# A change to a kernel

A Trainium2 kernel in raw Bass. Each change is traced through the code before it is run; then its result is given, and at the end why.

## The inputs

From the reference program:

~~~python
D_MODEL = 1024
BATCH = 1
SEQ = 1024
DEPTH = 1
DEC_BATCH = 8
DEC_SEQ = 4
PAST_LEN = 4096
PAGE_SIZE = 128
HEAD_DIM = 64
ATT_HEADS = 8
ATT_KV_HEADS = 2
ATT_REP = ATT_HEADS // ATT_KV_HEADS
CMP_BLOCK = 32
CMP_STRIDE = 16
CMP_HIDDEN = 64
SEL_BLOCK = 64
SEL_TOPN = 16
WINDOW = 512
SEL_Q_BLOCK = 64
WIN_Q_BLOCK = 128
N_BUCKETS = 32
MAX_DISTANCE = 128
SSD_HEADS = 8
SSD_HEAD_DIM = 64
SSD_GROUPS = 2
SSD_REP = SSD_HEADS // SSD_GROUPS
SSD_STATE = 64
SSD_CONV = 4
SSD_CHUNK = 128
D_ATT = ATT_HEADS * HEAD_DIM
D_SSD = SSD_HEADS * SSD_HEAD_DIM
D_MIX = D_ATT + D_SSD
D_KV = ATT_KV_HEADS * HEAD_DIM
D_CONV = D_SSD + 2 * SSD_GROUPS * SSD_STATE
D_FF = ((8 * D_MODEL // 3 + 255) // 256) * 256
OFF_KV = D_ATT
OFF_GATE = OFF_KV + 6 * D_KV
OFF_Z = OFF_GATE + 3 * ATT_HEADS
OFF_XBC = OFF_Z + D_SSD
OFF_DT = OFF_XBC + D_CONV
D_IN = OFF_DT + SSD_HEADS
RMS_EPS = 1e-6
SEL_FORCE = 1e30
kernel_name = 'hymba_nsa_ssd_step'
~~~

The reference program's inputs, by name, type and shape:

~~~text
x_prompt: float32 [1, 1024, 1024]
x_sample: float32 [8, 4, 1024]
cache_k_cmp: float32 [1, 320, 128, 2, 64]
cache_v_cmp: float32 [1, 320, 128, 2, 64]
cache_k_sel: float32 [1, 320, 128, 2, 64]
cache_v_sel: float32 [1, 320, 128, 2, 64]
cache_k_win: float32 [1, 8, 512, 2, 64]
cache_v_win: float32 [1, 8, 512, 2, 64]
state_conv: float32 [1, 8, 3, 768]
state_ssm: float32 [1, 8, 8, 64, 64]
page_table: int32 [8, 32]
norm_mix: float32 [1, 1024]
w_in: float32 [1, 1024, 2592]
q_norm: float32 [1, 64]
k_norm: float32 [1, 64]
cmp_pe: float32 [1, 2, 32, 64]
cmp_w1: float32 [1, 2, 32, 64, 64]
cmp_w2: float32 [1, 2, 64, 64]
rel_bias: float32 [32, 8]
conv_w: float32 [1, 4, 768]
conv_b: float32 [1, 768]
dt_bias: float32 [1, 8]
a_log: float32 [1, 8]
d_skip: float32 [1, 8]
ssd_norm: float32 [1, 512]
w_out: float32 [1, 1024, 1024]
norm_ffn: float32 [1, 1024]
w_gate: float32 [1, 1024, 2816]
w_up: float32 [1, 1024, 2816]
w_down: float32 [1, 2816, 1024]
~~~

## The kernel

This version passes the check below. Parts that the changes do not touch are left out, as marked.

~~~python
import math
from collections import deque, namedtuple
from contextlib import ExitStack, contextmanager
import numpy as np
import concourse.bass as bass
from concourse import mybir
from concourse.alu_op_type import AluOpType as ALU
ACT = mybir.ActivationFunctionType
AX = mybir.AxisListType
F32 = mybir.dt.float32
U32 = mybir.dt.uint32
I32 = mybir.dt.int32
P = 128
DM, SEQ, DB, DS, PAST, PAGE = 1024, 1024, 8, 4, 4096, 128
HD, NH, NG, REP = 64, 8, 2, 4
CSTRIDE, CHID, SELB, TOPN, WIN = 16, 64, 64, 15, 512
NBUCK, MAXDIST = 32, 128
DKV = NG * HD
DATT, DSSD, DCONV = NH * HD, 512, 768
# ... lines 20 to 27 left out
NT = SEQ // P
NS = DB * DS
KT = DM // P
TOK = SEQ + NS
# ... lines 32 to 35 left out
HI, LO = 0, 1
# ... lines 37 to 42 left out
    parts = {
        "ident": np.eye(P),
        "eps": np.full((P, 1), EPS),
        "ones": np.ones((P, P)),
        "tri": p[:, None] <= p[None, :],
        "far": np.where(p[None, :] > p[:, None], 0.0, NEG),
# ... lines 49 to 60 left out
    at, out = 0, []
# ... lines 62 to 73 left out
        half = NBUCK // 2
# ... lines 75 to 90 left out
def stage(nc, names):
    with ExitStack() as ctx:
        found = {}
        nums = []
        for name in names.split():
            count = 1
            if "*" in name:
                name, count = name.split("*")
            sems = [ctx.enter_context(nc.semaphore(f"{name}_{i}")) for i in range(int(count))]
            nums += [x.num for x in sems]
            found[name] = sems[0] if count == 1 else sems
        yield named(**found)
        with nc.Block() as block:
            @block.sync
            def _(sp):
                nums.sort()
                first = 0
                for i in range(1, len(nums) + 1):
                    if i == len(nums) or nums[i] != nums[i - 1] + 1:
                        sp.sem_clear(range(nums[first], nums[i - 1] + 1))
                        first = i
class Chain:
    def __init__(self, engine, sem):
        self.engine, self.sem, self.n = engine, sem, 0
    def __call__(self, instruction):
        self.n += 1
# ... lines 117 to 123 stand in the diff
W_RING, X_RING, EV_RING, RAW_RING = 3, 3, 3, 3
PIECE = TOK // 3
CONV, ROWS, ZGATE, NORM, SMALL = "conv", "rows", "z", "norm", "small"
def column_blocks():
# ... lines 128 to 132 left out
    out += [(NORM, 2, kv(2)), (NORM, 4, kv(4))]
    return out + [(NORM, 6 + r, [(r * HD, HD), (REP * HD + r * HD, HD)]) for r in range(REP)]
# ... lines 135 to 141 stand in the diff
    n = NT + 1
    rows = [P] * NT + [NS]
    blocks = column_blocks()
    kind = [x[0] for x in blocks]
# ... lines 146 to 148 left out
    by_act = [kind[b] == CONV for b, p in items]
    taken_before = [sum(1 for x in by_act[:i + 1] if x == by_act[i]) for i in range(N)]
    slot_of = {b: i % EV_RING for i, b in enumerate([b for b in range(len(blocks)) if kind[b] != NORM or blocks[b][1] < 6])}
    norms = [i for i, (b, p) in enumerate(items) if kind[b] == NORM]
    backs = [b for b in range(len(blocks)) if b in slot_of and kind[b] != CONV]
    back_groups = ((0, 4), (4, 8), (8, 9))
    back_at = {b: last_item[b] + (2 if kind[b] == NORM else 1) for b in backs}
# ... lines 156 to 158 left out
    CMP_BLOCKS = (6, 7)
    step = lambda kv, after: last_item[CMP_BLOCKS[kv]] + after
    SECOND_Q = blocks.index((NORM, 7, blocks[-3][2]))
    SOFTPLUS = back_at[kind.index(SMALL)] + 2
    KC_TURN = last_item[FIRST_NORM] + 1
    turn_at = {(0, 0): 3, (0, 1): 4, (1, 1): 5, (2, 0): 6, (2, 1): 7, (3, 1): 8}
    TA, TB, SUMS, SIDE = m.bank[4], m.bank[5], m.bank[6], m.bank[7]
    PROMPT_END = SEQ - 2 * PIECE
    a = Region(nc, m.att_end, m.end)
    ev = a("columns", [P, EV_RING, 3 + TOK])
    raw = a("w_in_raw", [P, RAW_RING, 4, P])
    u = a("u_parts_mix", [P, 2, KT, TOK], F32R)
    wp = a("w_in_parts", [P, W_RING, 2, KT, P], F32R)
    sq = a("squares", [P, 2, PIECE])
# ... lines 173 to 179 stand in the diff
    gains = d_("gains", [P, KT + 2])
    q_gain, k_gain = gains[:, KT:KT + 1], gains[:, KT + 1:KT + 2]
# ... lines 182 to 196 left out
    N_CMP = SEQ // CSTRIDE
# ... lines 198 to 208 left out
    tail = v_("conv_tail", [P, 6, 27])
    q_ = Region(nc, m.qT_start + 2 * SEQ * 4, m.kd_start)
# ... lines 211 to 216 stand in the diff
    dt_parts = [(slice(0, P), slice(0, NT)), (slice(0, NS), slice(NT, NT + 1))]
    raw_of = lambda q: raw_first[:, q, :, :] if q < RAW_RING else raw[:, q % RAW_RING, :, :]
# ... lines 219 to 228 left out
    FIRST_WIN = (SEQ - WIN) // P
    staged = [(b, i) for b in backs for i in range(3) if blocks[b][1] in (0, 1, 2, 4) and kind[b] != ZGATE and kind[b] != SMALL]
    n_stage = {x: k for k, x in enumerate(staged)}
    staged_dmas = [16 * sum(1 for y, (b, i) in enumerate(staged) if y % 2 == k and (blocks[b][1], i) != (4, 0)) for k in range(2)]
    n_back = {(b, i): k for k, (b, i) in enumerate([(b, i) for b in backs for i in range(3)])}
# ... lines 234 to 240 stand in the diff
            return s.first_landed[q] if q < RAW_RING else s.raw_landed[q % RAW_RING]
        def parted(engine, q):
# ... lines 243 to 246 left out
        def taken(engine, i):
            engine.wait_ge(s.taken_a if by_act[i] else s.taken_v, taken_before[i])
        def load_tables(sp):
# ... lines 250 to 254 left out
            sp.dma_start(state[:, :], io.state_conv.rearrange("o b k c -> (o b k) c")).then_inc(s.state_loaded, 16)
# ... lines 256 to 269 left out
        with nc.Block() as block:
            @block.sync
            def _(sp):
# ... lines 273 to 286 left out
                def store_back(b, i):
                    which = blocks[b][1]
                    lo, hi = back_groups[i]
# ... lines 290 to 300 left out
                    if which in (4, 5):
                        lo0, lo, hi = lo, max(lo, FIRST_WIN), hi
                        if hi <= lo:
                            return
                        dst = out_tiles(prompt_out[which])[:, lo - FIRST_WIN:hi - FIRST_WIN, :]
# ... lines 306 to 320 stand in the diff
                        sp.dma_start(flat(dst)[:, 0:WIN - DS, :], flat(old)[:, DS:WIN, :]).then_inc(s.kept, 16)
                def load_compression(kv, j):
# ... lines 323 to 343 left out
                for b in range(W_RING, len(blocks)):
# ... lines 345 to 352 left out
                    if b == 9:
                        sp.wait_ge(s.tail_taken, 2)
                        sp.dma_start(io.p_conv[0, 0, :, :], tail_rows[24:27, :]).then_inc(s.tail_stored, 16)
                        sp.dma_start(io.s_conv.rearrange("o b k c -> (o b k) c"), tail_rows[0:24, :]).then_inc(s.tail_stored, 16)
                        window_caches()
                    done = b - 4
# ... lines 359 to 377 stand in the diff
                                 ).then_inc(s.bias_loaded, 16)
                sp.wait_ge(s.taken_v, taken_before[last_item[SECOND_Q]])
                for q in range(2):
                    double_queries(sp, m, q, 0).then_inc(m.q_first, 16)
                    double_queries(sp, m, q, 0, 1).then_inc(m.q_first, 16)
                flat = lambda o: o.rearrange("o b t g d -> (o b) t (g d)")
                for dst, new in ((io.s_k_win, io.kw_new), (io.s_v_win, io.vw_new)):
                    sp.dma_start(flat(dst)[:, WIN - DS:WIN, :], new.rearrange("(b t) c -> b t c", b=DB)).then_inc(s.kept, 16)
                sp.wait_ge(s.tail_stored, 32)
# ... lines 387 to 389 left out
            def _(pe):
# ... lines 391 to 400 left out
                def product(i, k):
# ... lines 402 to 404 left out
                    if kind[b] == SMALL:
                        for part in (HI, LO):
                            mm = nc.tensor.matmul(bank[0:64, 0:PIECE], w[:, HI, 0:64], u[:, part, k, tokens(p)],
# ... lines 408 to 530 left out
            def _(act):
# ... lines 532 to 552 left out
                def take_conv(i):
# ... lines 554 to 570 left out
                    nc.scalar.activation(m.xc[:, b, 0:SEQ], ev[:, slot_of[b], 0:SEQ], ACT.Identity,
                                         bias=m.convb[:, b:b + 1], scale=m.convw[:, 0, b:b + 1])
# ... lines 573 to 580 left out
                def hide(kv):
                    act.wait_ge(s.added, kv + 1)
                    nc.scalar.activation(hid[:, kv, :, 0:N_CMP - 1], up[:, kv, :, 0:N_CMP - 1], ACT.Silu,
                                         bias=m.cmp_pre[:, kv:kv + 1]).then_inc(s.hidden_done, 1)
                def softplus():
# ... lines 586 to 588 left out
                    nc.scalar.activation(m.alog[:, :], m.alog[:, :], ACT.Exp).then_inc(s.head_decay, 1)
                    for rows_, tiles in dt_parts:
                        nc.scalar.activation(t2[rows_, tiles, :], t2[rows_, tiles, :], ACT.Ln,
                                             bias=c("one")[rows_, :]).then_inc(s.log_ready, 1)
                def square(i):
                    x_ = norms.index(i)
                    act.wait_ge(s.projected, i + 1)
# ... lines 596 to 601 stand in the diff
                    if x_ >= 2:
                        taken(act, norms[x_ - 2])
                    nc.scalar.activation(rs[:, x_ % 2, :], SUMS[:, 0:PIECE], ACT.Sqrt, scale=1.0 / HD, bias=c("eps")).then_inc(s.rooted, 1)
                def copy_back(b, i):
                    k = n_back[b, i]
                    lo, hi = back_groups[i]
# ... lines 608 to 656 left out
                for i, (b, p) in enumerate(items):
# ... lines 658 to 668 left out
                    if b == FIRST_NORM and p == 0:
                        nc.scalar.activation(st[:, 2:4], st[:, 0:2], ACT.Sqrt, scale=1.0 / HD,
                                             bias=c("eps")[0:N_CMP, :]).then_inc(s.kc_root, 1)
# ... lines 672 to 675 left out
                    for b2 in range(W_RING, len(blocks)):
                        if last_item[b2 - W_RING] == i:
                            w_hi(b2, 0)
                            w_hi(b2, 1)
# ... lines 680 to 685 stand in the diff
                        b2 = i - SOFTPLUS - 2
                        act.wait_ge(s.conv_done, 2 * (b2 + 1))
                        nc.scalar.activation(m.xc[:, b2, :], m.xc[:, b2, :], ACT.Silu).then_inc(s.silu_done, 1)
                roots(N - 1)
            @block.gpsimd
            def _(pool):
                def w_lo(b):
                    width = sum(y[1] for y in blocks[b][2])
                    for half in range(2):
# ... lines 695 to 699 left out
                        nc.gpsimd.tensor_tensor(low, raw_of(q)[:, :, 0:width],
                                                wp[:, b % W_RING, HI, 4 * half:4 * half + 4, 0:width].bitcast(F32),
                                                ALU.subtract).then_inc(s.w_ready, 1)
# ... lines 703 to 719 left out
            def _(dve):
# ... lines 721 to 801 left out
                def norm_kc():
                    dve.wait_ge(s.kc_root, 1)
                    dve.wait_ge(m.params_in, 16 * N_PARAMS)
# ... lines 805 to 809 left out
                def take_kc():
# ... lines 811 to 816 stand in the diff
                    for rows_, tiles in dt_parts:
# ... lines 818 to 894 left out
                for i, (b, p) in enumerate(items):
# ... lines 896 to 918 left out
                    if b == FIRST_NORM and p == 1:
# ... lines 920 to 925 stand in the diff
def place_compression(nc, m):
    sb = Region(nc, m.work_end, m.mix_start)
# ... lines 928 to 931 left out
def by_head_pair(ap):
# ... lines 933 to 939 stand in the diff
    xe = sb("x_to_end", [P, 2, DSSD])
    xes = sb("x_to_end_s", [NS, DSSD])
# ... lines 942 to 950 left out
    sums = sb("dta_sums", [P, 3, NT, 8])
# ... lines 952 to 962 left out
    XT, SIDE, SEG0, TURN, Y, YO, ST = 0, 1, 2, 4, 5, 6, 7
    rows = [NS] + [P] * NT
# ... lines 965 to 977 left out
    with stage(nc, "padded zeroed db_ready sums_ready sums_taken ex_ready s0_turned s0_taken cm_ready cpad_ready diag_ready bm_ready "
# ... lines 979 to 981 left out
        with nc.Block() as block:
# ... lines 983 to 1174 left out
            def _(dve):
# ... lines 1176 to 1266 left out
                def finish(i):
                    for g in range(NG):
                        part = out(i)[:, 256 * g:256 * (g + 1)]
# ... lines 1270 to 1297 left out
SUBS = PAGE // CSTRIDE
CW = CSTRIDE * DKV
# ... lines 1300 to 1321 stand in the diff
                [(WINB, t + 1 - win_tiles(t) + k, k * P, P) for k in range(win_tiles(t))] + [(CMP, 0, CC, cmp_keys(t))])
    def fills(u):
        x = tiles(u)
        return [x[i:i + 2] for i in range(0, len(x), 2)]
# ... lines 1326 to 1344 stand in the diff
            @block.sync
            def _(sp):
                def load_sample_compression():
                    for kv in range(2):
                        for j in range(2):
                            src = io.cmp_w1[0, kv, 16 * j:16 * (j + 1), :, :].rearrange("(q s) d h -> (s d) q h", s=2)
                            sp.dma_start(w.w1[:, kv, :, j, :], src).then_inc(s.cmp_loaded, 16)
                        sp.dma_start(w.w2[:, kv, :], io.cmp_w2[0, kv, :, :]).then_inc(s.cmp_loaded, 16)
                def gates_by_row():
                    sp.wait_ge(s.gates_out, 16)
                    for b in range(DB):
                        for g in range(NG):
                            src = bass.AP(io.gate_dram.tensor, b * DS * 3 * NH + g * 3 * REP, [[3 * NH, DS], [3, REP], [1, 3]])
                            p0 = (b % B4) * 32 + g * 16
                            sp.dma_start(m.gate_rows[p0:p0 + 16, b // B4, :], src).then_inc(s.gates_in, 16)
                def sample_bias_tables(p0):
                    for q in range(DS):
                        sp.dma_start(m.srow[p0 + q * REP:p0 + (q + 1) * REP, :],
                                     bass.AP(m.bias_dram.tensor, (p0 // 16) % NG * REP * BCOPIES * BIASW + 127 - q,
                                             [[BCOPIES * BIASW, REP], [1, 132]])).then_inc(s.tables, 16)
# ... lines 1365 to 1389 stand in the diff
                sp.wait_ge(s.gates_in, 16 * DB * NG)
                sp.wait_ge(s.cmp_loaded, 16 * 6)
            @block.tensor
# ... lines 1393 to 1419 stand in the diff
                    F = first_fill[v] + f
                    if F >= 3:
                        copied(pe, F - 3)
                    for k, (br, _, col, width) in enumerate(fills(v)[f]):
                        pe.wait_ge(s.scaled, 2 * v + (1 if br == SEL else 2))
# ... lines 1425 to 1428 left out
                    x.then_inc(s.turned, 1)
                def weigh(v, f):
# ... lines 1431 to 1446 stand in the diff
                            scores(u, i)
# ... lines 1448 to 1465 stand in the diff
                    parts.append((dst[0:widths[-1], whole, :, :], src[0:widths[-1], whole, :, :]))
# ... lines 1467 to 1475 stand in the diff
                    t, g, rp = units[u]
                    n, branch, r = 4 * u + i, i // 2, i % 2
# ... lines 1478 to 1489 stand in the diff
                    x.then_inc(s.exp_done, 1)
                for u in range(U + BEHIND):
                    for i in range(4):
                        if u >= BEHIND:
                            for f in share(u - BEHIND, i):
                                if by_act[first_fill[u - BEHIND] + f]:
                                    copy(act, u - BEHIND, f)
                        if u < U:
# ... lines 1498 to 1504 stand in the diff
                    for r in range(2):
                        p = psel[:, u % RING_P, r, 0:(t + 1) * P]
                        x = nc.gpsimd.tensor_scalar(p, p, scale[:, u, r, SEL:SEL + 1], gate(r, SEL), ALU.mult, ALU.mult)
                    x.then_inc(s.scaled, 1)
                    pool.wait_ge(s.rated, 2 * u + 2)
# ... lines 1510 to 1512 left out
                    x.then_inc(s.scaled, 1)
            @block.vector
            def _(dve):
                chain = Chain(dve, s.dve_c)
                def add_bias(u, i):
# ... lines 1518 to 1538 stand in the diff
                    return chain(x)
                def prepare(u, i):
                    t, g, rp = units[u]
# ... lines 1542 to 1552 stand in the diff
                                                    ALU.min)
                    x.then_inc(s.prepared, 1)
                def rate(u, part):
                    dve.wait_ge(s.exp_done, 4 * u + 2 * part + 2)
                    brs = slice(SEL, SEL + 1) if part == 0 else slice(CMP, WINB + 1, WINB - CMP)
                    sc = scale[:, u, :, brs]
                    chain(nc.vector.tensor_scalar(sc, sums[:, u, :, brs], 1e-30, None, ALU.max))
# ... lines 1560 to 1586 stand in the diff
HW_ = CSTRIDE * DKV // 2
def sample_order():
    comp = lambda u, qs=range(8): [("comp", u, q) for q in qs]
    keys = lambda hb, js=range(8): [("keys", hb, j, b) for j in js for b in range(B4)]
# ... lines 1591 to 1593 left out
    fills = []
# ... lines 1595 to 1632 left out
    at = {fill: f for f, fill in enumerate(order)}
# ... lines 1634 to 1640 left out
        kind = order[f][0]
# ... lines 1642 to 1819 left out
                def weigh(f, hb, i):
                    copied(pe, f)
                    if hb and i == 0:
                        pe.wait_ge(s.o_ready, 1)
                    if i < 8 and i % 2 == 0:
                        for b in range(B4):
                            chunk_here(pe, ("values", hb, i // 4, i % 4 // 2, b))
                    if i == 8:
                        pe.wait_ge(s.masked, hb + 1)
                        pe.wait_ge(s.win_v_in, 48 * (hb + 1))
                    pt = w.fill[:, f % SLOTS, :].rearrange("p (k q) -> p k q", k=4)
                    for k in range(4):
                        n = 4 * i + k
                        rows = P if n < 38 else DS
                        bank, col = (7, 0) if n < 32 or n == 39 else (6, 0) if n < 34 else (6, P)
                        for b in range(B4):
                            mm = nc.tensor.matmul(m.bank[bank][32 * b:32 * b + 32, col:col + P],
                                                  pt[0:rows, k, 32 * b:32 * b + 32], value(hb, b, n),
                                                  start=n in (0, 32, 34), stop=n in (39, 33, 38))
                    mm.then_inc(s.used, 1)
# ... lines 1840 to 2107 left out
    sb = Region(nc, m.sample_end, m.work_end)
# ... lines 2109 to 2111 left out
    w.fill = sb("turned", [P, SLOTS, 512])
# ... lines 2113 to 2132 left out
    w.rows = sb("half_rows", [P, 2, 2 * DB], U32)
# ... lines 2134 to 2149 left out
    raw = nc.alloc_sbuf_tensor_at("w_out_raw", [P, KT, DM], F32, offset=m.base_end)
# ... lines 2151 to 2157 left out
    rows = [P] * NT + [NS]
# ... lines 2159 to 2313 left out
FT = DFF // P
QUARTER = TOK // 4
PRODUCTS = (1, 3, 5, 4, 2, 6, 7)
# ... lines 2317 to 2334 left out
        for part in (HI, LO):
# ... lines 2336 to 2339 left out
    for k, (i, part) in enumerate(rest):
# ... lines 2341 to 2357 left out
    raw = [m.gate_raw, up_raw]
    wp, w_whole = {}, {}
    for n in range(14):
        region = mid if n < 11 else top
# ... lines 2362 to 2368 left out
    pairs = FT // 2
    last = pairs - 1
    banks = ({1: 0, 3: 1, 5: 2, 4: 3, 2: 4, 6: 5, 7: 6}, {1: 7, 3: 2, 5: 0, 4: 3, 2: 1, 6: 4, 7: 5})
    needs = ({1: 10, 3: 11, 5: 14, 4: 13, 2: 15, 6: 16, 7: 8}, {1: 3, 3: 10, 5: 11, 4: 13, 2: 14, 6: 11, 7: 15})
    bank = lambda tg, i: m.bank[banks[tg][i]][:, 0:QUARTER]
# ... lines 2374 to 2595 left out
def stage_ffn_down(nc, io, m):
    NC, GR, RG, RR = 512, 2, 4, G_RING
    NGR = FT // GR
    N = 2 * NGR
    sb = Region(nc, m.w_down_at, m.end)
# ... lines 2601 to 2767 left out
class Region:
    def __init__(self, nc, start, end):
        self.nc, self.at, self.end = nc, start, end
    def __call__(self, name, shape, dtype=F32):
        size = int(np.prod(shape[1:])) * (2 if dtype == mybir.dt.bfloat16 else 4)
        t = self.nc.alloc_sbuf_tensor_at(name, list(shape), dtype, offset=self.at)
        self.at += -(-size // 32) * 32
        assert self.at <= self.end, (name, self.at, self.end)
        return t
class Memory:
    def __init__(self, nc):
        self.psum = nc.alloc_psum_tensor("banks", [P, 8 * 512], F32)
        self.bank = [self.psum[:, i * 512:(i + 1) * 512] for i in range(8)]
        start, end = -(-nc.sbuf_base // 32) * 32, nc.sbuf_usable_end // 32 * 32
        self.base_start = start
        sb = Region(nc, start, end)
# ... lines 2784 to 2791 left out
        self.rows = sb("rows", [P, 2 * DB], U32)
# ... lines 2793 to 2800 left out
        self.kwTs = sb("kwTs", [P, NS])
# ... lines 2802 to 2808 stand in the diff
        self.z_start = sb.at
        self.z = sb("z", [P, NT + 1, DSSD])
        self.z_end = sb.at
        self.xc = sb("conv_out", [P, 6, TOK])
# ... lines 2813 to 2819 stand in the diff
        self.att_end = sb.at
# ... lines 2821 to 2828 stand in the diff
        return self.consts[:, a:b]
# ... lines 2830 to 2836 stand in the diff
            m.g_stored, m.g_landed, m.w_landed = several("g_stored", 2), several("g_landed", G_RING), several("w_landed", FT)
# ... lines 2838 to 2874 left out
~~~

## The check

Each version is built for the chip and then run in the instruction-level simulator with its race detector on. The run must end, and the outputs must be finite and agree with the reference within bounds. A version can fail by a data race, a semaphore race, a deadlock, NaN or inf, wrong values, a read of memory that it has not written, or a refusal by the build. The simulator fills memory that was never written with NaN and refuses most reads of bytes that still belong to an earlier tile. The race detector takes semaphore waits and drains, with what follows from them, as order. Queue order serves between TensorE's matmuls and transposes, except in the row-tile case below; on another engine it does not order a compute instruction's write after an earlier compute instruction's read, whatever the distance. It also counts as data races, when nothing orders them, two engines on one PSUM bank and 32-partition quadrant, reads included; two matmuls from different row tiles of one tiling mode into one bank and quadrant; and two Pool instructions in which different Q7 cores both read or both write the same 16 partitions, the cores being counted from each operand's start partition. A wait on an engine's compute instruction covers its earlier compute instructions. Most reads of SBUF or PSUM bytes last written under another tensor's name are refused, padding included.

## Change 1, to the kernel above

~~~diff
--- before.py
+++ after.py
@@ -117,7 +117,7 @@
         instruction.then_inc(self.sem, 1)
         self.engine.wait_ge(self.sem, self.n)
         return instruction
-Q_SLOTS = 4
+Q_RAW, Q_UNITS = 2, 4
 BCOPIES = 16
 T_ORDER = (1, 3, 5, 7, 6, 4, 2, 0)
 Q_PAIRS = [(t, g) for t in T_ORDER for g in range(NG)]
@@ -135,7 +135,7 @@
 def double_queries(sp, m, n, rp, half=0):
     t, g = Q_PAIRS[n]
     heads = slice(2 * rp, 2 * rp + 2)
-    return sp.dma_start(m.qd[64 * half:64 * half + 64, n % Q_SLOTS, heads, :],
+    return sp.dma_start(m.qd[64 * half:64 * half + 64, n % Q_RAW, heads, :],
                         m.qT[64 * g:64 * g + 64, heads, t * P:(t + 1) * P])
 def stage_project(nc, io, m):
     c = m.c
@@ -173,7 +173,7 @@
     rs = a("head_rstd", [P, 2, PIECE])
     early = Region(nc, m.att_end, m.end)
     m.bias = early("bias", [P, NH, 256])
-    m.qd = early("q_twice", [P, Q_SLOTS, REP, P])
+    m.qd = early("q_twice", [P, Q_RAW, REP, P])
     m.prompt_att_start = early.at
     d_ = Region(nc, m.sample_end, m.z_start)
     ss = d_("x_stats", [P, 8])
@@ -211,6 +211,7 @@
     first = Region(nc, m.qT_start, m.qT_start + 2 * SEQ * 4)
     raw_first = first("w_in_first", [P, RAW_RING, 4, P])
     kc = first("kc_tok", [N_CMP, DKV])
+    low_kc = first("kc_low", [P, NG, N_CMP])
     st = first("kc_stats", [N_CMP, 4])
     t1 = first("dt_low", [P, NT + 1, 8])
     t2 = first("dt_exp", [P, NT + 1, 8])
@@ -234,7 +235,7 @@
     with stage(nc, "x_loaded*3 raw_landed*3 first_landed*3 w_first w_hi w_ready x_root x_scaled x_turned u_whole u_hi u_ready projected taken_a "
                    "taken_v squared summed rooted turned_back copied_back stored*2 stored_v kept consts_in rest_in gains_in gains_turned gains_ready warmed pages_in "
                    "filled bias_mm bias_row bias_stored page_float page_row padded tapped conv_done silu_done "
-                   "state_loaded state_turned state_taken tail_kept tail_turned tail_taken tail_stored keys_done small_folded "
+                   "state_loaded state_turned state_taken tail_kept tail_turned tail_taken tail_stored keys_done keys_hi keys_split small_folded "
                    "w1_loaded w2_loaded pe_loaded pe_put cmp_summed shifted added hidden_done projected_cmp taken_cmp kc_stats "
                    "kc_root kc_normed kc_turned low_ready log_ready head_decay bias_loaded act_c dve_c") as s:
         def landed(q):
@@ -306,15 +307,6 @@
                     else:
                         dst = out_tiles(prompt_out[which])[:, lo:hi, :]
                     sp.dma_start(dst, src[:, lo:hi, :] if which in (3, 5) else stage_rows[:, 0:hi - lo, :]).then_inc(sem, 16)
-                def double_keys(br, b):
-                    sp.wait_ge(s.keys_done, br + 1)
-                    if br == 0:
-                        sp.wait_ge(s.cmp_summed, 2)
-                    src = ev[:, slot_of[b], 3:3 + SEQ]
-                    for g in range(NG):
-                        for half in range(2):
-                            sp.dma_start(m.kd[64 * half:64 * half + 64, br, g, :], src[64 * g:64 * g + 64, :]
-                                         ).then_inc(m.keys_in, 16)
                 def window_caches():
                     flat = lambda o: o.rearrange("o b t g d -> (o b) t (g d)")
                     for dst, old in ((io.s_k_win, io.cache_k_win), (io.s_v_win, io.cache_v_win)):
@@ -359,19 +351,15 @@
                     if done in slot_of and kind[done] in (ROWS, NORM):
                         for i in range(3):
                             store_back(done, i)
-                    if kind[done] == NORM and done in slot_of:
-                        double_keys(blocks[done][1] // 2 - 1, done)
                 for done in range(len(blocks) - 4, len(blocks)):
                     if done in slot_of and kind[done] in (ROWS, NORM):
                         for i in range(3):
                             store_back(done, i)
-                    if kind[done] == NORM and done in slot_of:
-                        double_keys(blocks[done][1] // 2 - 1, done)
                 for k in range(2):
                     sp.wait_ge(s.stored[k], staged_dmas[k])
                 sp.wait_ge(s.stored_v, 16 * 5)
-                sp.wait_ge(m.keys_in, 16 * 8)
                 sp.wait_ge(s.bias_stored, 16)
+                sp.wait_ge(s.keys_split, 2 * 2)
                 for p0 in range(0, P, BCOPIES):
                     sp.dma_start(m.bias[p0:p0 + BCOPIES, :, :],
                                  bass.AP(m.bias_dram.tensor, 127 - p0, [[BIASW - 1, BCOPIES], [BCOPIES * BIASW, NH], [1, 256]])
@@ -596,6 +584,14 @@
                     if x_ >= 2:
                         act.wait_ge(s.summed, x_ - 1)
                     nc.scalar.activation(sq[:, x_ % 2, :], m.bank[i % 4][:, 0:PIECE], ACT.Square).then_inc(s.squared, 1)
+                def keys_hi(b):
+                    br, src = blocks[b][1] // 2 - 1, ev[:, slot_of[b], 3:3 + SEQ]
+                    act.wait_ge(s.keys_done, br + 1)
+                    if br == 0:
+                        act.wait_ge(s.cmp_summed, 2)
+                    nc.scalar.activation(m.kd[0:64, br, 0, :], src[0:64, :], ACT.Copy)
+                    nc.scalar.activation(m.kd[64:P, br, 1, :], src[64:P, :], ACT.Copy).then_inc(s.keys_hi, 1)
+                    nc.scalar.activation(m.kd[0:64, br, 1, :], src[64:P, :], ACT.Copy).then_inc(s.keys_split, 1)
                 def roots(i):
                     x_ = norms.index(i)
                     act.wait_ge(s.summed, x_ + 1)
@@ -680,6 +676,8 @@
                     for b2 in backs:
                         if back_at[b2] <= i < back_at[b2] + 3:
                             copy_back(b2, i - back_at[b2])
+                        if kind[b2] == NORM and i == back_at[b2] + 3:
+                            keys_hi(b2)
                     if i == SOFTPLUS:
                         softplus()
                     if SOFTPLUS + 2 <= i < SOFTPLUS + 8:
@@ -811,6 +809,16 @@
                     dve.wait_ge(s.kc_turned, 1)
                     nc.vector.tensor_copy(m.kcd[0:64, 0, :], SIDE[0:64, 0:N_CMP])
                     nc.vector.tensor_copy(m.kcd[0:64, 1, :], SIDE[64:P, 0:N_CMP])
+                    nc.vector.tensor_copy(m.kcd[64:P, 0, :], SIDE[0:64, 0:N_CMP])
+                    chain(nc.vector.tensor_copy(m.kcd[64:P, 1, :], SIDE[64:P, 0:N_CMP]))
+                    nc.vector.tensor_copy(low_kc[64:P, 0, :], SIDE[0:64, 0:N_CMP])
+                    chain(nc.vector.tensor_copy(low_kc[64:P, 1, :], SIDE[64:P, 0:N_CMP]))
+                    nc.vector.tensor_tensor(m.kcd[64:P, :, :], low_kc[64:P, :, :], m.kcd[64:P, :, :].bitcast(F32), ALU.subtract)
+                def keys_lo(b):
+                    br, src = blocks[b][1] // 2 - 1, ev[:, slot_of[b], 3:3 + SEQ]
+                    dve.wait_ge(s.keys_hi, br + 1)
+                    nc.vector.tensor_tensor(m.kd[64:P, br, 0, :], src[0:64, :], m.kd[0:64, br, 0, :].bitcast(F32), ALU.subtract)
+                    nc.vector.tensor_tensor(m.kd[64:P, br, 1, :], src[64:P, :], m.kd[64:P, br, 1, :].bitcast(F32), ALU.subtract).then_inc(s.keys_split, 1)
                 def low_steps():
                     dve.wait_ge(s.copied_back, n_back[kind.index(SMALL), 2] + 1)
                     dve.wait_ge(m.params_in, 16 * N_PARAMS)
@@ -920,6 +928,9 @@
                         norm_kc()
                     if i == KC_TURN + 1:
                         take_kc()
+                    for b2 in backs:
+                        if kind[b2] == NORM and i == back_at[b2] + 3:
+                            keys_lo(b2)
                     if i - 1 in norms:
                         normed(i - 1)
                 normed(N - 1)
@@ -933,7 +944,7 @@
     return ap.rearrange("o b (i h) p n -> (h p) (o b) i n", h=2)
 def stage_ssd(nc, io, m):
     c = m.c
-    sb = Region(nc, m.qT_start, m.work_end - 2048)
+    sb = Region(nc, m.qT_start, m.work_end)
     td = sb("dt_steps", [P, 2, 8, P])
     seg = sb("seg", [P, 2, 8, P])
     xdt = sb("xdt", [P, 2, DSSD])
@@ -1300,22 +1311,29 @@
 def stage_prompt_attention(nc, io, m):
     c = m.c
     assert SEQ // SELB <= 16
-    sb = Region(nc, m.prompt_att_start, m.work_end - 2048)
+    sb = Region(nc, m.prompt_att_start, m.work_end)
     BEHIND, RING_P = 2, 3
     psel = sb("p_sel", [P, RING_P, 2, SEQ])
     pwc = sb("p_win_cmp", [P, RING_P, 2, 704])
-    SLOTS_P = 4
-    pt = sb("p_T", [P, SLOTS_P, 2, 2, P])
+    SLOTS_P = 8
+    pt = sb("p_T", [P, 4, 2, 2, P])
+    qs = sb("q_parts", [P, Q_UNITS, 2, 2, P], F32R)
     U = NT * NG * 2
     negmax = sb("neg_max", [P, U, 2, 3])
     sums = sb("row_sums", [P, U, 2, 3])
     scale = sb("row_scale", [P, U, 2, 3])
-    QS, qd, pairs = Q_SLOTS, m.qd, Q_PAIRS
+    qd, pairs = m.qd, Q_PAIRS
     CMP, SEL, WINB = 0, 1, 2
     CC = 640
     units = [(t, g, rp) for t, g in pairs for rp in range(2)]
     win_tiles = lambda t: min(t, 4) + 1
     cmp_keys = lambda t: 8 * t + 7
+    keys_of = lambda t, branch: (t + 1) * P if branch == 0 else win_tiles(t) * P
+    def pt_slot(F):
+        x = F % SLOTS_P
+        if x < 4:
+            return pt[:, x, :, :, :]
+        return m.mix[:, 2 * (x - 4):2 * (x - 4) + 2, 3 * 256:DM].rearrange("p k (r q) -> p k r q", r=2)
     def tiles(u):
         t = units[u][0]
         return ([(SEL, k, k * P, P) for k in range(t + 1)] +
@@ -1326,19 +1344,37 @@
     first_fill = [0]
     for u in range(U):
         first_fill.append(first_fill[-1] + len(fills(u)))
-    LAG = 2
+    LAG, TOGETHER_P, O_SLOTS = 2, 4, 4
     by_act = [True for F in range(first_fill[-1])]
     copies_before = [sum(1 for x in by_act[:F + 1] if x == by_act[F]) for F in range(first_fill[-1])]
     def share(u, i):
         n = len(fills(u))
         return range(n * i // 4, n * (i + 1) // 4)
     def halves(n):
-        return [(0, n // 2), (n // 2, n)]
+        return [(0, n)] if n <= 512 else [(0, n // 2), (n // 2, n)]
+    def cmp_at(n, t):
+        return 1024 * (n % 2) + (512 if keys_of(t, 1) <= 512 else 384)
+    def near(n, keys):
+        a = max(0, keys - 256)
+        lo = halves(keys)[-1][0]
+        at = 1024 * (n % 2) + 512 * (len(halves(keys)) - 1) - lo
+        return slice(at + a, at + keys), slice(256 - keys + a, 256)
+    weighed_at, turned_at, pending = {}, {}, deque()
+    for u in range(U + BEHIND):
+        for i in range(4):
+            for f in share(u - BEHIND, i) if u >= BEHIND else ():
+                pending.append((u - BEHIND, f))
+            weighed_at[u, i] = []
+            if len(pending) >= LAG + TOGETHER_P or (u, i) == (U + BEHIND - 1, 3):
+                while len(pending) > (LAG if (u, i) != (U + BEHIND - 1, 3) else 0):
+                    weighed_at[u, i].append(pending.popleft())
+    ends_at = {step: [v for v, f in weighed_at[step] if f == len(fills(v)) - 1] for step in weighed_at}
+    burst_end = {v: first_fill[weighed_at[step][-1][0]] + weighed_at[step][-1][1] + 1 for step in ends_at for v in ends_at[step]}
     def head(u, r):
         t, g, rp = units[u]
         return g * REP + 2 * rp + r
     w = place_compression(nc, m)
-    with stage(nc, "gates_out gates_in tables cmp_loaded q_second q_third q_loaded*4 scored prepared exp_done rated scaled turned copied_v copied_a weighted o_taken dve_c") as s:
+    with stage(nc, "gates_out gates_in tables cmp_loaded q_second q_loaded*2 q_split scored prepared exp_done rated scaled turned copied_v copied_a weighted o_taken dve_c pool_c") as s:
         def copied(engine, F):
             engine.wait_ge(s.copied_a if by_act[F] else s.copied_v, copies_before[F])
         with nc.Block() as block:
@@ -1365,25 +1401,21 @@
                 for half in range(2):
                     for q in range(2):
                         double_queries(sp, m, q, 1, half).then_inc(s.q_second, 16)
-                for rp in range(2):
-                    for half in range(2):
-                        for q in range(2, QS):
-                            double_queries(sp, m, q, rp, half).then_inc(s.q_third, 16)
                 sp.dma_start(io.gate_dram, m.gates[0:NS, NT, :]).then_inc(s.gates_out, 16)
-                for n, (t, g) in list(enumerate(pairs))[QS:]:
-                    sp.wait_ge(s.scored, 8 * (n - QS + 1))
-                    if n == QS + 1:
+                for n, (t, g) in list(enumerate(pairs))[Q_RAW:]:
+                    sp.wait_ge(s.q_split, 2 * (n - Q_RAW + 1))
+                    if n == 5:
                         gates_by_row()
-                    if n == QS + 2:
+                    if n == 6:
                         load_sample_compression()
-                    if n == QS + 3:
+                    if n == 7:
                         for i in range(4):
                             sp.dma_start(m.hin[:, :, i % 2, i // 2, :], by_head_pair(io.state_ssm)[:, :, i, :]
                                          ).then_inc(m.ssm_loaded, 16)
-                        sp.dma_start(m.ssdn[:, :], bass.AP(io.ssd_norm.tensor, 0, [[0, P], [1, DSSD]])).then_inc(m.ssm_loaded, 16)
+                        sp.dma_start(m.ssdn, bass.AP(io.ssd_norm.tensor, 0, [[0, P], [1, DSSD]])).then_inc(m.ssm_loaded, 16)
                     for half in range(2):
-                        sp.dma_start(qd[64 * half:64 * half + 64, n % QS, :, :], m.qT[64 * g:64 * g + 64, :, t * P:(t + 1) * P]
-                                     ).then_inc(s.q_loaded[n % QS], 16)
+                        sp.dma_start(qd[64 * half:64 * half + 64, n % Q_RAW, :, :], m.qT[64 * g:64 * g + 64, :, t * P:(t + 1) * P]
+                                     ).then_inc(s.q_loaded[n % Q_RAW], 16)
                 for p0 in range(0, P, 16):
                     sample_bias_tables(p0)
                 sp.wait_ge(s.tables, 16 * 32)
@@ -1393,27 +1425,20 @@
             def _(pe):
                 def scores(u, i):
                     t, g, rp = units[u]
-                    n, branch, r = 4 * u + i, i // 2, 2 * rp + i % 2
-                    q = qd[:, (u // 2) % QS, r, :]
-                    if i == 0 and u == 0:
-                        pe.wait_ge(m.q_first, 16 * 4)
-                    if i == 0 and u == 1:
-                        pe.wait_ge(s.q_second, 16 * 4)
-                    if i == 0 and u == 4:
-                        pe.wait_ge(s.q_third, 16 * 8)
-                    if u // 2 >= QS:
-                        pe.wait_ge(s.q_loaded[(u // 2) % QS], 32 * (u // 2 // QS))
+                    n, branch = 4 * u + i, i // 2
+                    pe.wait_ge(s.q_split, u + 1)
                     if n >= 2:
                         pe.wait_ge(s.exp_done, n - 1)
-                    keys = (t + 1) * P if branch == 0 else win_tiles(t) * P
+                    keys = keys_of(t, branch)
                     lo = (t + 1) * P - keys
-                    for h, (a, b) in enumerate(halves(keys)):
-                        rows = slice(64 * h, 64 * h + 64)
-                        mm = nc.tensor.matmul(m.bank[2 * (n % 2) + h][:, 0:b - a], q[rows, :],
-                                              m.kd[rows, branch, g, lo + a:lo + b], start=True, stop=True)
+                    parts = [(m.bank[2 * (n % 2) + h][:, 0:b - a], m.kd[:, branch, g, lo + a:lo + b])
+                             for h, (a, b) in enumerate(halves(keys))]
                     if branch == 1:
-                        mm = nc.tensor.matmul(m.bank[2 * (n % 2)][:, 384:384 + cmp_keys(t)], q[0:64, :],
-                                              m.kcd[0:64, g, 0:cmp_keys(t)], start=True, stop=True)
+                        at = cmp_at(n, t)
+                        parts.append((m.psum[:, at:at + cmp_keys(t) + 1], m.kcd[:, g, 0:cmp_keys(t) + 1]))
+                    for out, k in parts:
+                        for part in (HI, LO):
+                            mm = nc.tensor.matmul(out, qs[:, u % Q_UNITS, part, i % 2, :], k, start=part == HI, stop=part == LO)
                     mm.then_inc(s.scored, 1)
                 def turn(v, f):
                     t, g, rp = units[v]
@@ -1431,16 +1456,15 @@
                     t, g, rp = units[v]
                     F = first_fill[v] + f
                     copied(pe, F)
-                    if f == 0 and v >= 1:
-                        pe.wait_ge(s.o_taken, v)
+                    at = v % O_SLOTS * P
                     for k, (br, kt, col, width) in enumerate(fills(v)[f]):
                         x = (m.vc[0:width, g * HD:(g + 1) * HD] if br == CMP else
                              m.v[:, kt, 0 if br == SEL else 1, g * HD:(g + 1) * HD])
                         for r in range(2):
-                            mm = nc.tensor.matmul(m.bank[7][64 * r:64 * r + 64, 0:P], x, pt[0:width, F % SLOTS_P, k, r, :],
+                            mm = nc.tensor.matmul(m.bank[7][64 * r:64 * r + 64, at:at + P], x, pt_slot(F)[0:width, k, r, :],
                                                   start=(br == SEL and kt == 0), stop=(br == CMP))
                     mm.then_inc(s.weighted, 1)
-                behind = deque()
+                ended = 0
                 for u in range(U + BEHIND):
                     for i in range(4):
                         if u < U:
@@ -1448,18 +1472,18 @@
                         if u >= BEHIND:
                             for f in share(u - BEHIND, i):
                                 turn(u - BEHIND, f)
-                                behind.append((u - BEHIND, f))
-                                if len(behind) > LAG:
-                                    weigh(*behind.popleft())
-                while behind:
-                    weigh(*behind.popleft())
+                        if weighed_at[u, i] and ended:
+                            pe.wait_ge(s.o_taken, ended)
+                        for v, f in weighed_at[u, i]:
+                            weigh(v, f)
+                        ended += len(ends_at[u, i])
             def copy(engine, v, f):
                 F = first_fill[v] + f
                 engine.wait_ge(s.turned, F + 1)
                 if F >= SLOTS_P:
                     engine.wait_ge(s.weighted, F - SLOTS_P + 1)
                 widths = [x[3] for x in fills(v)[f]]
-                dst, src = pt[:, F % SLOTS_P, :, :, :], m.bank[4 + F % 3][:, :].rearrange("p (k r q) -> p k r q", k=2, r=2)
+                dst, src = pt_slot(F), m.bank[4 + F % 3][:, :].rearrange("p (k r q) -> p k r q", k=2, r=2)
                 whole = sum(1 for x in widths if x == P)
                 parts = [(dst[:, 0:whole, :, :], src[:, 0:whole, :, :])] if whole else []
                 if whole < len(widths):
@@ -1467,9 +1491,9 @@
                 for to, have in parts:
                     x = nc.scalar.activation(to, have, ACT.Copy) if by_act[F] else nc.vector.tensor_copy(to, have)
                 x.then_inc(s.copied_a if by_act[F] else s.copied_v, 1)
-            def region(i, n, width, at=0):
-                half = width // 2
-                return m.psum[:, 1024 * (n % 2):1024 * (n % 2) + 1024].rearrange("p (h k) -> p h k", h=2)[:, :, 0:half]
+            def region(n, keys):
+                parts = len(halves(keys))
+                return m.psum[:, 1024 * (n % 2):1024 * (n % 2) + 512 * parts].rearrange("p (h k) -> p h k", h=parts)[:, :, 0:keys // parts]
             @block.scalar
             def _(act):
                 def exps(u, i):
@@ -1478,12 +1502,12 @@
                     act.wait_ge(s.prepared, n + 1)
                     if u >= RING_P:
                         act.wait_ge(s.turned, first_fill[u - RING_P + 1])
-                    keys = (t + 1) * P if branch == 0 else win_tiles(t) * P
+                    keys = keys_of(t, branch)
                     br, dst = (SEL, psel) if branch == 0 else (WINB, pwc)
-                    x = nc.scalar.activation(dst[:, u % RING_P, r, 0:keys].rearrange("p (h k) -> p h k", h=2), region(i, n, keys),
-                                             ACT.Exp, bias=negmax[:, u, r, br:br + 1], accum_out=sums[:, u, r, br:br + 1])
+                    x = nc.scalar.activation(dst[:, u % RING_P, r, 0:keys].rearrange("p (h k) -> p h k", h=len(halves(keys))),
+                                             region(n, keys), ACT.Exp, bias=negmax[:, u, r, br:br + 1], accum_out=sums[:, u, r, br:br + 1])
                     if branch == 1:
-                        at = 1024 * (n % 2) + 384
+                        at = cmp_at(n, t)
                         x = nc.scalar.activation(pwc[:, u % RING_P, r, CC:CC + cmp_keys(t)], m.psum[:, at:at + cmp_keys(t)],
                                                  ACT.Exp, bias=negmax[:, u, r, CMP:CMP + 1],
                                                  accum_out=sums[:, u, r, CMP:CMP + 1])
@@ -1498,7 +1522,26 @@
                             exps(u, i)
             @block.gpsimd
             def _(pool):
+                chain = Chain(pool, s.pool_c)
+                def split_queries(u):
+                    n, rp = divmod(u, 2)
+                    if n >= Q_RAW:
+                        pool.wait_ge(s.q_loaded[n % Q_RAW], 32 * (n // Q_RAW))
+                    elif rp == 0:
+                        pool.wait_ge(m.q_first, 16 * 4)
+                    else:
+                        pool.wait_ge(s.q_second, 16 * 4)
+                    if u >= Q_UNITS:
+                        pool.wait_ge(s.scored, 4 * (u - Q_UNITS + 1))
+                    raw, part = qd[:, n % Q_RAW, 2 * rp:2 * rp + 2, :], qs[:, u % Q_UNITS, :, :, :]
+                    chain(nc.gpsimd.tensor_copy(part[:, HI, :, :], raw))
+                    nc.gpsimd.tensor_tensor(part[:, LO, :, :], raw, part[:, HI, :, :].bitcast(F32),
+                                            ALU.subtract).then_inc(s.q_split, 1)
+                for u in range(3):
+                    split_queries(u)
                 for u in range(U):
+                    if u + 3 < U:
+                        split_queries(u + 3)
                     t, g, rp = units[u]
                     gate = lambda r, br: m.gates[:, t, 3 * head(u, r) + br:3 * head(u, r) + br + 1]
                     pool.wait_ge(s.rated, 2 * u + 1)
@@ -1518,21 +1561,15 @@
                     t, g, rp = units[u]
                     n, branch = 4 * u + i, i // 2
                     bias = m.bias[:, head(u, i % 2), :]
-                    keys = (t + 1) * P if branch == 0 else win_tiles(t) * P
-                    half = keys // 2
-                    parts = []
-                    a = max(0, keys - 256)
-                    for h, (lo, hi) in enumerate(halves(keys)):
-                        b0, b1 = max(a, lo), hi
-                        if b1 > b0:
-                            at = 1024 * (n % 2) + 512 * h - lo
-                            parts.append((m.psum[:, at + b0:at + b1], bias[:, 256 - keys + b0:256 - keys + b1]))
+                    keys = keys_of(t, branch)
+                    x, y = near(n, keys)
+                    parts = [(m.psum[:, x], bias[:, y])]
                     if branch == 1:
                         if t >= 4:
                             parts.append((m.psum[:, 1024 * (n % 2):1024 * (n % 2) + P], c("far")))
                         first = max(0, 8 * t - 9)
                         col = 159 + 16 * (first - 8 * t)
-                        at = 1024 * (n % 2) + 384
+                        at = cmp_at(n, t)
                         parts.append((m.psum[:, at + first:at + cmp_keys(t)], bias[:, col:256:16]))
                     for k, (x, table) in enumerate(parts):
                         x = nc.vector.tensor_tensor(x, x, table, ALU.add)
@@ -1542,11 +1579,11 @@
                     n, branch, r = 4 * u + i, i // 2, i % 2
                     dve.wait_ge(s.scored, n + 1)
                     add_bias(u, i)
-                    keys = (t + 1) * P if branch == 0 else win_tiles(t) * P
+                    keys = keys_of(t, branch)
                     br = SEL if branch == 0 else WINB
-                    x = nc.vector.tensor_reduce(negmax[:, u, r, br:br + 1], region(i, n, keys), AX.XY, ALU.max, negate=True)
+                    x = nc.vector.tensor_reduce(negmax[:, u, r, br:br + 1], region(n, keys), AX.XY, ALU.max, negate=True)
                     if branch == 1:
-                        at = 1024 * (n % 2) + 384
+                        at = cmp_at(n, t)
                         chain(nc.vector.tensor_reduce(negmax[:, u, r, CMP:CMP + 1], m.psum[:, at:at + cmp_keys(t)], AX.X,
                                                       ALU.max, negate=True))
                         x = nc.vector.tensor_scalar(negmax[:, u, r, CMP:CMP + 1], negmax[:, u, r, CMP:CMP + 1], 1e29, None,
@@ -1560,27 +1597,28 @@
                     nc.vector.reciprocal(sc, sc).then_inc(s.rated, 1)
                 def take_o(v):
                     t, g, rp = units[v]
-                    dve.wait_ge(s.weighted, first_fill[v + 1])
+                    dve.wait_ge(s.weighted, burst_end[v])
                     k = 2 * g + rp
-                    nc.vector.tensor_copy(m.mix[:, t, k * P:(k + 1) * P], m.bank[7][:, 0:P]).then_inc(s.o_taken, 1)
-                taken = 0
+                    at = v % O_SLOTS * P
+                    nc.vector.tensor_copy(m.mix[:, t, k * P:(k + 1) * P], m.bank[7][:, at:at + P]).then_inc(s.o_taken, 1)
+                ended = []
                 for u in range(U + BEHIND):
                     for i in range(4):
                         if u < U:
                             prepare(u, i)
                         if u >= BEHIND:
                             for f in share(u - BEHIND, i):
-                                F = first_fill[u - BEHIND] + f
-                                if not by_act[F]:
+                                if not by_act[first_fill[u - BEHIND] + f]:
                                     copy(dve, u - BEHIND, f)
-                                if F - LAG + 1 == first_fill[taken + 1]:
-                                    take_o(taken)
-                                    taken += 1
                         if i == 0 and 1 <= u <= U:
                             rate(u - 1, 1)
                         if i == 2 and u < U:
                             rate(u, 0)
-                take_o(U - 1)
+                        for v in ended:
+                            take_o(v)
+                        ended = ends_at[u, i]
+                for v in ended:
+                    take_o(v)
 SCORES = PAST // SELB + 1
 RING = 12
 SLOTS = 8
@@ -2802,7 +2840,7 @@
         self.dt_start = sb.at
         self.dt = sb("dt", [P, NT + 1, 16])
         self.cmp_pre = sb("cmp_pe_sum", [CHID, 2])
-        self.kcd = sb("kc_twice", [P, NG, SEQ // CSTRIDE])
+        self.kcd = sb("kc_parts", [P, NG, SEQ // CSTRIDE], F32R)
         self.vc = sb("vc", [SEQ // CSTRIDE, DKV])
         self.sample_end = sb.at
         sb("projection_scalars", [P, 40])
@@ -2813,7 +2851,7 @@
         self.qT_start = sb.at
         self.qT = sb("qT", [P, REP, SEQ])
         self.kd_start = sb.at
-        self.kd = sb("keys_twice", [P, 2, NG, SEQ])
+        self.kd = sb("key_parts", [P, 2, NG, SEQ], F32R)
         self.kd_end = sb.at
         self.v_start = sb.at
         self.v = sb("v", [P, NT + 1, 2, DKV])
@@ -2821,8 +2859,8 @@
         self.end = end
         self.mix_start = end - (NT + 1) * DM * 4
         self.work_end = self.mix_start - 8960
-        self.ssdn = nc.alloc_sbuf_tensor_at("ssdn", [P, DSSD], F32, offset=self.work_end - 2048)
         self.mix = nc.alloc_sbuf_tensor_at("mix", [P, NT + 1, DM], F32, offset=self.mix_start)
+        self.ssdn = self.mix[:, NT, 0:DSSD]
         self.hin = self.mix[:, 0:DB, DATT:DATT + 4 * HD].rearrange("p b (i g d) -> p b i g d", i=2, g=NG)
     def c(self, name):
         a, b = CONST_COLS[name]
@@ -2830,7 +2868,7 @@
 def program(nc, io):
     m = Memory(nc)
     with (nc.semaphore("bias_in") as m.bias_in,
-          nc.semaphore("params_in") as m.params_in, nc.semaphore("gate_in") as m.gate_in, nc.semaphore("keys_in") as m.keys_in,
+          nc.semaphore("params_in") as m.params_in, nc.semaphore("gate_in") as m.gate_in,
           nc.semaphore("q_first") as m.q_first, nc.semaphore("ssm_loaded") as m.ssm_loaded):
         with ExitStack() as ctx:
             several = lambda name, n: [ctx.enter_context(nc.semaphore(f"{name}_{i}")) for i in range(n)]
~~~

### Trace

1. Hunks in order.
- `Q_SLOTS` gives way to `Q_RAW, Q_UNITS = 2, 4`; `m.qd` shrinks to 2 slots.
- New `low_kc` [128, 2, 64] in region `first`.
- New semaphores `keys_hi`, `keys_split`.
- `double_keys` DMAs and their calls go, with the wait on `m.keys_in`; SP now waits `s.keys_split >= 4` before the `m.bias` loads.
- ScalarE gains `keys_hi`: three copies from `ev` into `m.kd`.
- VectorE `take_kc` gains five ops on `m.kcd` and `low_kc`; new `keys_lo` has two subtracts into `m.kd`.
- The SSD and attention regions grow by 2048 bytes; `m.ssdn` moves into `m.mix[:, NT, 0:DSSD]`.
- Attention: `SLOTS_P = 8`, four slots inside `m.mix`; `qs` in F32R; new `halves`, `cmp_at`, `near`, `weighed_at`, `burst_end`; semaphores `q_split`, `pool_c`, `q_loaded*2`.
- SP query loads wait on `q_split`.
- `scores` becomes two 128-row matmuls per part; `weigh` writes bank 7 at four column slots.
- Pool gains `split_queries`; `add_bias`, `prepare`, `exps`, `take_o` follow the new layout.
- `m.kcd` and `m.kd` become F32R.

2. Who writes `m.kd`. For each `br`: ScalarE writes `kd[0:64, br, 0]` from `src[0:64]`, `kd[64:P, br, 1]` from `src[64:P]` (increments `keys_hi`), then `kd[0:64, br, 1]` from `src[64:P]` (increments `keys_split`). VectorE writes `kd[64:P, br, 0]` and rewrites `kd[64:P, br, 1]`. All four quarters are written. `dve.wait_ge(s.keys_hi, br + 1)` covers the first two ScalarE copies, which are the only ones VectorE reads. The third copy lands in partitions 0 to 63 of group 1, which VectorE does not touch. The two NORM blocks in `backs` are those with 2 and 4, giving `br` 0 and 1; `keys_split` receives 2 per block, total 4, which is the full count SP waits for.

3. Start partitions of the two-input VectorE ops.
- First of `keys_lo`: `tensor_tensor(m.kd[64:P, br, 0, :], src[0:64, :], m.kd[0:64, br, 0, :].bitcast(F32))`. Both inputs start at partition 0; only the output starts at 64.
- Second: `src[64:P]` and `m.kd[64:P, br, 1]`, both at 64.
- `take_kc`: `low_kc[64:P]` and `m.kcd[64:P]`, both at 64.
The Trainium skill, "VectorE: DVE Perf Modes", says the back end compares the start partitions of the SBUF inputs and refuses on a difference, and that the hang needs two inputs in different quadrants. Neither condition arises. The moves from 0 to 64 are single-input copies or output shifts.

4. Waits lost with `double_keys`: `keys_done` and `cmp_summed`. Both reappear in `keys_hi`, and VectorE inherits them through `keys_hi`. Can `ev` be overwritten under the new readers? The two blocks are the last members of `slot_of`, since the query blocks carry 6 and above, so no later block takes those slots. `m.bias` and `m.qd` lie over `ev`, both regions starting at `m.att_end`; the bias DMAs follow `sp.wait_ge(s.keys_split, 2 * 2)`, and `double_queries` comes later on SP. That wait covers the last `ev` read of each engine. Is the wait chain cyclic? `keys_lo` at `i == back_at + 3` needs ScalarE at the same `i`, which needs `keys_done`; its increment is left out. In VectorE's loop `keys_lo` precedes `normed(i - 1)`, and the block's own last item is `i - 5`, already passed.

5. `take_kc`. The first `chain` covers the `kcd` writes, the second the `low_kc` writes, before the subtract reads both. All 64 columns are written, so `kcd[:, g, 0:cmp_keys + 1]` at t = 7 reads 64 written columns. `low_kc` is 512 bytes in an 8192-byte region holding 6144 + 512 + 512 + 32 + 288 + 288 = 7776 in the printed lines.

6. Arithmetic. Rows 0 to 63 of `kd` hold the rounded key, rows 64 to 127 the remainder; `qd` holds q twice. The HI matmul gives q_hi·(k_hi + k_lo), the LO matmul adds q_lo·(k_hi + k_lo). The sum is q·k.

7. Score banks. t = 1: 256 keys, one bank, compressed scores at column 512, the second bank. t = 3, window 512: the same. t = 5, window 640: halves of 320, compressed at 384 in the first bank, up to 384 + 48; its `start` comes after both window groups have finished and clears bits only. `near` at 640: a = 384, lo = 320, columns 576 to 832, the second bank's 64 to 320. At 1024: a = 768 ≥ 512. At 768: a = 512 ≥ 384. At 896: 640 ≥ 448. At 128: a = 0, bias 128:256. The last 256 keys always fit the last half. All score matmuls now use 128 rows, so no row tiles share a bank.

8. Query ring. Pool waits `q_first >= 64` for u = 0, 2, `q_second >= 64` for u = 1, 3, then `q_loaded[n % 2] >= 32 * (n // 2)`: n = 2 gives 32, n = 15 gives 224. SP reloads slot n % 2 after `q_split >= 2(n - 1)`, when pair n − 2 is split, so one pair of DMAs is in flight per semaphore. `qs` slot reuse waits `scored >= 4(u - 3)`. Deadlock? `split_queries(u + 3)` needs scores of u − 1, which TensorE issues before it needs `scaled` of u. Pool operands all start at partition 0 with `chain` between the two ops.

9. Bank 7. `weigh` runs in unit order, so `start` of unit v + 1 follows the last matmul of v; a group that spans bursts meets no foreign `start`. `take_o(v)` waits `burst_end[v]`, the end of the burst, and the next burst waits `o_taken >= ended`. Reads and writes of the bank alternate. A burst holds few fills: pending is at most 5 before a step, and t = 7 has 14 tiles, 7 fills, at most 2 per step, so at most 7 pending and 5 weighed. The final drain: t = 0 units have 2 fills, up to 7 pending span at most 4 units, four distinct slots. With 7 pending, `copy` of F waits for the weighing of F − 8, already issued. VectorE calls `take_o` one step late, after `prepare(u, i + 1)`, whose scores precede the TensorE wait.

10. Slots inside `m.mix`. Slots 4 to 7 use tiles 0 to 7, columns 768 to 1024. `take_o` writes columns below 512, `m.hin` occupies 512 to 768, `m.ssdn` is tile 8, columns 0 to 512. All are disjoint and under the name `mix`; each slot is written by `copy` before `weigh` reads it. Who writes `mix[:, NT, 0:512]` in the sample stage, and when `ssdn` is last read, is left out. The attention region loses 4096 bytes of `qd`, gains 8192 of `qs` and 2048 of room; its total cannot be formed.

11. Weighing. No printed line yields a fault. Open points are the `ssdn` lifetime, the region total and the acceptance of F32R outputs from ScalarE and Pool, of which the Trainium skill does not say more. The riskiest new access is the `m.bias` load over `ev`, closed by `sp.wait_ge(s.keys_split, 2 * 2)`. The version is expected to pass.

Verdict before the run: it passes the check (chance of passing: 60 in 100).

### Result

The version passed the check.

## Why change 1 passed

A near version failed with a data race:

~~~text
PsumBankConflict: PSUM bank conflict (core 0): PE WRITE(banks) and the earlier DVE READ(banks) both use PSUM bank 7, partitions 0-31, and nothing orders them: the earlier instruction is DVE instruction #335 and engine PE is only synchronized with DVE instructions through #331.
Prior Instruction I-7707 : DVE TensorCopy wait:S[weighted_0]>=12 out=[dt.float32@mix_74_set+1408:[[9216, 128], [1, 128]]] in=[dt.float32@banks_set+3968:[[4096, 128], [1, 128]]]  update:S[o_taken_0]++1
[cut]
~~~

From that version to this one:

~~~diff
--- before.py
+++ after.py
@@ -1370,4 +1370,5 @@
                     weighed_at[u, i].append(pending.popleft())
     ends_at = {step: [v for v, f in weighed_at[step] if f == len(fills(v)) - 1] for step in weighed_at}
+    burst_end = {v: first_fill[weighed_at[step][-1][0]] + weighed_at[step][-1][1] + 1 for step in ends_at for v in ends_at[step]}
     def head(u, r):
         t, g, rp = units[u]
@@ -1456,6 +1457,4 @@
                     F = first_fill[v] + f
                     copied(pe, F)
-                    if f == 0 and v >= O_SLOTS:
-                        pe.wait_ge(s.o_taken, v - O_SLOTS + 1)
                     at = v % O_SLOTS * P
                     for k, (br, kt, col, width) in enumerate(fills(v)[f]):
@@ -1466,4 +1465,5 @@
                                                   start=(br == SEL and kt == 0), stop=(br == CMP))
                     mm.then_inc(s.weighted, 1)
+                ended = 0
                 for u in range(U + BEHIND):
                     for i in range(4):
@@ -1473,6 +1473,9 @@
                             for f in share(u - BEHIND, i):
                                 turn(u - BEHIND, f)
+                        if weighed_at[u, i] and ended:
+                            pe.wait_ge(s.o_taken, ended)
                         for v, f in weighed_at[u, i]:
                             weigh(v, f)
+                        ended += len(ends_at[u, i])
             def copy(engine, v, f):
                 F = first_fill[v] + f
@@ -1595,5 +1598,5 @@
                 def take_o(v):
                     t, g, rp = units[v]
-                    dve.wait_ge(s.weighted, first_fill[v + 1])
+                    dve.wait_ge(s.weighted, burst_end[v])
                     k = 2 * g + rp
                     at = v % O_SLOTS * P
~~~

The riskiest place is PSUM bank 7, which now holds four output slots, `at = v % O_SLOTS * P`, written by `weigh` and read by `take_o`. The rule comes from the check and from the Trainium skill, "PSUM — Partial Sum Buffer": two engines on one bank and quadrant collide even on disjoint columns, so the guard goes by bank, not by address.

Two waits make the engines alternate. `dve.wait_ge(s.weighted, burst_end[v])` holds the copy until the last matmul of the burst has finished. `pe.wait_ge(s.o_taken, ended)` holds the next burst until every finished unit has been copied out.

The near version guarded by column slot. `take_o` waited only for `first_fill[v + 1]`, and `weigh` waited for `o_taken` only when reusing a slot, `v - O_SLOTS + 1`. The message shows the earlier instruction, the copy I-7707, waiting `weighted_0 >= 12`, which is unit 3's count: t = 1 has 2 + 2 + 1 = 5 tiles, 3 fills per unit, so 12 is `first_fill[4]`, the end of unit 3. Its source offset 3968 = 7 × 512 + 3 × 128 is slot 3. The later matmul is cut from the message. In TensorE's order the next write to bank 7 after unit 3 is the first fill of unit 4, in slot 0, which waited only `o_taken >= 1`. In this version the burst that opens with that fill waits `o_taken >= 4`, which covers the copy of unit 3, so `pe.wait_ge(s.o_taken, ended)` is the line that removes the reported conflict. Behaviour on the chip: not run.

The trace in hindsight. The forecast was right. Step 9 decided it: it paired `burst_end[v]` with `o_taken >= ended`, the lines the near version lacked. Step 11 named the `m.bias` load over `ev` as riskiest; the near run points to bank 7. Step 9 is true but loose on "t = 0 units have 2 fills, up to 7 pending" at the drain: `share` adds 1 fill at the last step to at most 5, so at most 6; the four-slot conclusion stands. Steps 4, 5 and 10 rested on left-out lines. The pass settles, for the build and simulator, the region totals, the F32R outputs from ScalarE and Pool, and the `ssdn` lifetime.

To carry over. When one PSUM bank is split into column slots that TensorE writes and another engine reads, check that the waits alternate the engines over the whole bank in both directions; a wait on slot reuse alone leaves them colliding.
